# A change to a kernel

A Trainium2 kernel in raw Bass. Each change is traced through the code before it is run; then its result is given, and at the end why.

## The inputs

From the reference program:

~~~python
D_MODEL = 1024
BATCH = 1
SEQ = 512
DEPTH = 1
DEC_BATCH = 1
DEC_SEQ = 2048
PAST_LEN = 128
GRID_W = 64
GLA_HEADS = 4
GLA_DK = 64
GLA_DV = 128
GLA_LOWRANK = 16
GLA_TAU = 16.0
GLA_CHUNK = 64
NA_HEADS = 8
NA_DH = 64
NA_WIN_R = 8
NA_WIN_C = 16
NA_QBLOCK_C = 16
NA_BAND_C = 32
MIX_W = GLA_HEADS * GLA_DV + NA_HEADS * NA_DH
D_FF = 2816
CONV_W = 3
LN_EPS = 1e-5
RMS_EPS = 1e-6
DEEPNORM_ALPHA = (2.0 * DEPTH) ** 0.25
DEEPNORM_BETA = (8.0 * DEPTH) ** -0.25
IN_SIZES = (GLA_HEADS * GLA_DK, GLA_HEADS * GLA_DK, GLA_HEADS * GLA_DV, GLA_HEADS * GLA_DV,
            2 * GLA_LOWRANK, NA_HEADS * NA_DH, NA_HEADS * NA_DH, NA_HEADS * NA_DH)
IN_W = sum(IN_SIZES)
kernel_name = 'hymba_gla_natten_deepnorm_encoder'
_drawn_inputs = setup_inputs
def setup_inputs(seed: int = 0) -> dict:
    key = jax.random.key(seed)
    ks = jax.random.split(key, 24)
    nrm = lambda k, shape, scale: jax.random.normal(k, shape, jnp.float32) * scale
    gain = lambda k, shape: 1.0 + 0.02 * jax.random.normal(k, shape, jnp.float32)
    return {
        'x_prompt': nrm(ks[0], (BATCH, SEQ, D_MODEL), 1.0),
        'x_sample': nrm(ks[1], (DEC_BATCH, DEC_SEQ, D_MODEL), 1.0),
        'ln_in_g': gain(ks[2], (D_MODEL,)),
        'ln_in_b': nrm(ks[3], (D_MODEL,), 0.02),
        'w_in': nrm(ks[4], (DEPTH, D_MODEL, IN_W), D_MODEL ** -0.5),
        'gla_gate_w_fwd': nrm(ks[5], (DEPTH, GLA_LOWRANK, GLA_HEADS * GLA_DK), GLA_LOWRANK ** -0.5),
        'gla_gate_b_fwd': nrm(ks[6], (DEPTH, GLA_HEADS * GLA_DK), 0.1),
        'gla_gate_w_bwd': nrm(ks[7], (DEPTH, GLA_LOWRANK, GLA_HEADS * GLA_DK), GLA_LOWRANK ** -0.5),
        'gla_gate_b_bwd': nrm(ks[8], (DEPTH, GLA_HEADS * GLA_DK), 0.1),
        'gla_norm_g': gain(ks[9], (DEPTH, GLA_DV)),
        'na_rpb': nrm(ks[10], (DEPTH, NA_HEADS, 2 * NA_WIN_R - 1, 2 * NA_WIN_C - 1), 0.1),
        'w_out': nrm(ks[11], (DEPTH, MIX_W, D_MODEL), DEEPNORM_BETA * MIX_W ** -0.5),
        'ln1_g': gain(ks[12], (DEPTH, D_MODEL)),
        'ln1_b': nrm(ks[13], (DEPTH, D_MODEL), 0.02),
        'w_up': nrm(ks[14], (DEPTH, D_MODEL, 2 * D_FF), D_MODEL ** -0.5),
        'conv_w': nrm(ks[15], (DEPTH, CONV_W, 2 * D_FF), CONV_W ** -0.5),
        'conv_b': nrm(ks[16], (DEPTH, 2 * D_FF), 0.02),
        'w_down': nrm(ks[17], (DEPTH, D_FF, D_MODEL), DEEPNORM_BETA * D_FF ** -0.5),
        'ln2_g': gain(ks[18], (DEPTH, D_MODEL)),
        'ln2_b': nrm(ks[19], (DEPTH, D_MODEL), 0.02),
    }
def setup_inputs(seed=0):
    import zlib
    import numpy as np
    out = dict(_drawn_inputs(seed))
    spreads = {}
    factors = {'gla_gate_w_fwd': 3.559,
     'gla_gate_b_fwd': 8.0,
     'gla_gate_w_bwd': 3.74,
     'gla_gate_b_bwd': 8.0,
     'gla_norm_g': 8.0,
     'na_rpb': 8.0,
     'ln1_g': 2.77,
     'conv_b': 6.759,
     'ln2_g': 8.43,
     'ln2_b': 8.253,
     'ln1_b': 6.307}
    for name, (base, spread) in spreads.items():
        noise = np.random.default_rng([zlib.crc32(name.encode()), seed]).standard_normal(out[name].shape)
        drawn = base * np.exp(spread * noise) if base else spread * noise
        out[name] = __import__('jax').numpy.asarray(drawn.astype(out[name].dtype))
    for name, factor in factors.items():
        out[name] = (out[name] * factor).astype(out[name].dtype)
    return out
~~~

## The kernel

This version passes the check below. Parts that the changes do not touch are left out, as marked.

~~~python
from contextlib import ExitStack
import concourse.bass as bass
from concourse import mybir
import numpy as np
ALU = mybir.AluOpType
ACT = mybir.ActivationFunctionType
F32 = mybir.dt.float32
F32R = mybir.dt.float32r
I32 = mybir.dt.int32
AX_X = mybir.AxisListType.X
P = 128
D = 1024
# ... lines 13 to 18 left out
NT = TOK // P
# ... lines 20 to 22 left out
GRID_W, WIN_R, WIN_C, QB_C, BAND = 64, 8, 16, 16, 32
D_FF = 2816
FC = D_FF // P
# ... lines 26 to 38 left out
    eng.nop(nofuse=True)
def three_pass(pe, out, lhs, rhs, first, last, skip=False):
# ... lines 41 to 76 left out
    def sem(self, name):
        if self.cleared:
            return self.nc.alloc_semaphore(name=f"{self.stage}_{name}")
        self.sems.append(self.ctx.enter_context(self.nc.semaphore(f"{self.stage}_{name}")))
        return self.sems[-1]
# ... lines 82 to 105 left out
def project_gla(nc, shared, x, ln_g, ln_b, w_pass, w_lr, w_gate, b_gate, norm_g, ident_in, causal_in,
# ... lines 107 to 141 left out
    with nc.cleanup_on_exit(), ExitStack() as ctx:
        st = Store(nc, ctx, "front", cleared=True)
# ... lines 144 to 190 left out
        w_hi, w_lo = st.sem("w_hi"), st.sem("w_lo")
# ... lines 192 to 216 left out
        def need(eng, sem, value):
            if value > 0:
                eng.wait_ge(sem, value)
# ... lines 220 to 247 left out
        def _(sp):
# ... lines 249 to 286 left out
            def copy_bias(a, side):
                src = rpb_pad[side::2, ROWS_U - 1 - a:ROWS_U - 1 - a + BIAS_ROWS, :].rearrange("h (o r) x -> h o (r x)", o=1)
# ... lines 289 to 560 left out
        def _(dve):
# ... lines 562 to 627 left out
            def update(h, d, n):
                c, to = (fwd, bwd)[d][n]
                done, sums = ((fwd_step[h % 2], u_fwd), (bwd_step[h % 2], u_bwd))[d]
# ... lines 631 to 717 left out
        def _(pe):
# ... lines 719 to 729 left out
            def dense(n):
# ... lines 731 to 751 left out
                for u in range(UNITS):
                    part = slice(u * P, (u + 1) * P)
# ... lines 754 to 793 left out
            def scores(j, n):
# ... lines 795 to 798 left out
                for t in range(GT):
                    part = slice(t * P, (t + 1) * P)
# ... lines 801 to 804 left out
            def outputs(j, n):
# ... lines 806 to 816 left out
                for t in range(GT):
                    part = slice(t * P, (t + 1) * P)
# ... lines 819 to 856 left out
ROWS_U = BLK // GRID_W
# ... lines 858 to 860 left out
BIAS_ROWS, BIAS_COLS = 16, 48
# ... lines 862 to 870 left out
PARTS = ((8, 4, 12, 4), (20, 0, 16, 12), (36, 0, 12, 16), (0, 4, 8, 20))
# ... lines 872 to 889 left out
def natten(nc, shared, xt_s, w_pair, tok_v, rpb_rep, col_mask, row_mask, ident_in, mix_hi, mix_lo, w_out):
# ... lines 891 to 897 left out
    with nc.cleanup_on_exit(), ExitStack() as ctx:
        st = Store(nc, ctx, "near", cleared=True)
# ... lines 900 to 920 left out
        w_hi, w_lo = st.sem("w_hi"), st.sem("w_lo")
# ... lines 922 to 932 left out
        def need(eng, sem, value):
            if value > 0:
                eng.wait_ge(sem, value)
# ... lines 936 to 1022 left out
        def _(pool):
            def load_bias(p):
                need(pool, table_done, 6 * len(PARTS) * p)
                for a in range(ROWS_U):
                    base = rpb_rep[p, a]
                    src = bass.AP(tensor=base.tensor, offset=base.offset + QB_C - 1,
# ... lines 1029 to 1034 left out
            for p in range(PAIRS):
# ... lines 1036 to 1038 left out
                for i, (row, e0, n, after) in enumerate(PARTS):
                    if p:
                        pool.wait_ge(biased, 2 * ((p - 1) * JOBS + after))
                    done = (p * len(PARTS) + i) * 6
# ... lines 1043 to 1046 left out
                    for side in range(2):
                        for t in range(3):
                            part = table[:, side, t, row:row + n, :]
# ... lines 1050 to 1100 left out
        def _(dve):
# ... lines 1102 to 1107 left out
            def evict(n):
# ... lines 1109 to 1111 left out
                dve.tensor_tensor(q[:, 1, b, :].rearrange(order, b=NQB, c=QB_C),
                                  acc[:, (2 * B) % 3, :].rearrange("p (a b c) -> p a b c", b=NQB, c=QB_C),
                                  q[:, 0, b, :].bitcast(F32).rearrange(order, b=NQB, c=QB_C), ALU.subtract).then_inc(qk_lo, 1)
                dve.wait_ge(qk_hi, 2 * B + 2)
                dve.tensor_tensor(k[:, 1, b * BLK:(b + 1) * BLK], acc[:, (2 * B + 1) % 3, :],
                                  k[:, 0, b * BLK:(b + 1) * BLK].bitcast(F32), ALU.subtract).then_inc(qk_lo, 1)
            def add_bias(j):
# ... lines 1119 to 1124 left out
                for side in range(2):
                    bias_u = table[:, side, COL_TYPE[cb], row:row + groups * KG, :].rearrange("p r c -> p (r c)")
                    dve.tensor_tensor_reduce(s[:, j % N_S, side, :n], ps_s[:, side, :n], bias_u, 1.0, -3.0e38,
                                             ALU.add, ALU.max, mx[:, j % N_S, side:side + 1]).then_inc(biased, 1)
# ... lines 1129 to 1143 left out
            def out_lo(j):
# ... lines 1145 to 1147 left out
                dve.tensor_tensor(o[:, i % 2, 1, :].rearrange(view, b=NQB, c=QB_C),
                                  ps_o[:].rearrange("p (b a c) -> p b a c", b=NQB, c=QB_C),
                                  o[:, i % 2, 0, :].bitcast(F32).rearrange(view, b=NQB, c=QB_C), ALU.subtract).then_inc(o_lo, 1)
            for n in range(-1, STEPS):
# ... lines 1152 to 1164 left out
                if n == NSTEPS + 18:
                    dve.wait_ge(w_next_hi, 1)
                    dve.tensor_tensor(w_next[:, 0, 1], raw_next[:, 0], w_next[:, 0, 0].bitcast(F32),
                                      ALU.subtract).then_inc(w_next_lo, 1)
        @block.tensor
        def _(pe):
            def dense(n):
# ... lines 1172 to 1174 left out
                if n % PER_PASS < KC:
                    pe.wait_ge(w_lo, m + 1)
                xs = xr[:, n % N_XRING, 0, :], xr[:, n % N_XRING, 1, :]
                for u in range(2):
                    part = slice(u * P, (u + 1) * P)
# ... lines 1180 to 1233 left out
HALF = D // 2
# ... lines 1235 to 1238 left out
NSB, PHASES = 3, 7
# ... lines 1240 to 1246 left out
PASSES = tuple(tuple(range(c, min(c + 4, 16))) for c in range(0, 16, 4)) + ((16, 17, 18), (19, 20, 21))
LANES = 4
XQ, QUADS = 6, 6
FIRST_ORDER = (0, 2, 1, 3, 4, 5, 6)
OP_PHASE = (0, 2, 3, 6, 1, 5, 4)
PIECES = 2 * PHASES
# ... lines 1253 to 1255 left out
LAST_OPS = ("b11", "b21", "t2", "b22", "t3", "t1", "t4")
# ... lines 1257 to 1261 left out
YT = 4
KH = FC // 2
DOWN_W = ("b11", "b21", "t1", "b22", "t2", "t3", "t4")
# ... lines 1265 to 1274 stand in the diff
DBANK = (7, 3, 4, 5, 6)
DPAIRS = ((9, 8, 7, 6, 5), (4, 3, 2, 1, 0))
PER_PHASE = len(KSPAN) * DLANES
NVISIT = DHALVES * PHASES * PER_PHASE
AW = KSPAN[0][1] * P
def down_visits():
    out = []
    for half in range(DHALVES):
        for phase in range(PHASES):
# ... lines 1284 to 1288 left out
VISITS = down_visits()
# ... lines 1290 to 1292 left out
def phase_before(v):
    half, phase, _, l = VISITS[v]
# ... lines 1295 to 1297 left out
def mlp_tables():
# ... lines 1299 to 1303 left out
    items, sums, quads = [], [], []
    for q, cs in enumerate(PASSES):
# ... lines 1306 to 1309 left out
        for i in FIRST_ORDER if q == 0 else range(PHASES):
            for l, c in enumerate(cs):
                own = len(quads)
                if i != 1:
                    part = {0: (0, 0), 2: (0, 1), 3: (1, 1), 4: (0, 0), 5: (1, 1), 6: (0, 1)}[i]
# ... lines 1315 to 1317 left out
def trunk(nc, shared, xln, mix_hi, mix_lo, w_out, w_up, w_down, conv, ln1_g, ln1_b, ln2_g, ln2_b, ident_in,
          x1, xop, g_s, wop, y_all):
    steps, items, sums, quads = mlp_tables()
# ... lines 1321 to 1323 left out
    lanes_of = [len(PASSES[q]) for q, _, _ in steps]
# ... lines 1325 to 1335 left out
    for k, (q, l, _) in enumerate(sums):
        at = ("a", "b")[l // 2] if q == 0 else (3 * q - 1) * PHASES + (-2, -1)[l // 2]
        sum_at.setdefault(at, []).append(k)
    for k, (q, i, l, _) in enumerate(items):
# ... lines 1340 to 1345 left out
    for tag in tags:
        for k in sum_at.get(tag, []):
            combos.append(("sum", k))
            sum_no[k] = 2 * len(sum_no) + 2 + len(combo_no)
        for k in sched.get(tag, []):
            if items[k][1] in (3, 4, 6):
                combos.append(("item", k))
                combo_no[k] = 2 * len(sum_no) + 1 + len(combo_no)
    quad_order = []
# ... lines 1355 to 1362 stand in the diff
        for k in sum_at.get(tag, []):
            quad_order += [(tag, number) for number in sums[k][2]]
        for k in sched.get(tag, []):
            if items[k][1] != 1:
                quad_order.append((tag, items[k][3]))
    quad_at = {number: r for r, (_, number) in enumerate(quad_order)}
    w_order = {k: r for r, k in enumerate(k for tag in tags for k in sched.get(tag, []))}
    convs = [(s, l) for s in range(NSTEP_UP // PHASES) for l in range(len(PASSES[s // NSB]))]
    conv_no = {sl: k for k, sl in enumerate(convs)}
    raws, raws_of, lo_release = [], [], []
    for v in range(NVISIT):
        half, phase, g, l = visit_at(v)
# ... lines 1375 to 1380 left out
    for v in range(NVISIT):
        _, phase, g, _ = visit_at(v)
# ... lines 1383 to 1387 left out
    for v in range(NVISIT):
        _, _, g, l = visit_at(v)
        if l == DLANES - 1:
            done_of.append(("wd_used", KH * (v // PER_PHASE) + KSPAN[g][1]))
        else:
            lane_visits += 1
            done_of.append(("d_done", lane_visits))
    norm_at = {}
# ... lines 1396 to 1403 stand in the diff
    with ExitStack() as ctx:
        st = Store(nc, ctx, "trunk")
        ring, spare = shared.ring, shared.spare
        m, w_first, raw = shared.trunk()
        with ExitStack() as sooner:
            rows_f = sooner.enter_context(nc.sbuf_tensor("trunk_rows", [P, 8 * D], F32))
        w_rest = st.sb("w_rest", [P, KC - NW, 2, D], F32R)
        with ExitStack() as early:
            x1t = early.enter_context(nc.sbuf_tensor("trunk_x1t", [P, 3, KC, NMAX], F32))
# ... lines 1413 to 1424 left out
        s2_flat = s2[:].rearrange("p l n -> p (l n)")
# ... lines 1426 to 1452 left out
        w_combined, w_hi, w_lo = st.sem("w_combined"), st.sem("w_hi"), st.sem("w_lo")
        xq_in = [st.sem(f"xq_in_{i}") for i in range(XQ)]
        xq_used, ph_done = st.sem("xq_used"), st.sem("ph_done")
        act_read, dve_read = st.sem("act_read"), st.sem("dve_read")
# ... lines 1457 to 1464 stand in the diff
        wu_hi, wu_lo = st.sem("wu_hi"), st.sem("wu_lo")
        wd_used, d_done, d_read = st.sem("wd_used"), st.sem("d_done"), st.sem("d_read")
        x1_in = [st.sem(f"x1_in_{t}") for t in range(2 * DLANES)]
        y_stored = [st.sem(f"y_stored_{t}") for t in range(2 * DLANES)]
        block = ctx.enter_context(nc.Block())
        def need(eng, sem, value):
            if value > 0:
                eng.wait_ge(sem, value)
# ... lines 1473 to 1543 left out
        def quad_ready(eng, number):
            r = quad_at[number]
            eng.wait_ge(quad_in[r % QUADS], 16 * (r // QUADS + 1))
        def quad_of(number):
            return quad[:, quad_at[number] % QUADS, :]
# ... lines 1549 to 1559 left out
        def piece(number):
# ... lines 1561 to 1563 left out
            if sb < NSB - 1:
                slot, kc = ((first, low), (first, high), (second, low), (second, high), (second, low), (first, high),
                            (second, high))[o]
                phase = OP_PHASE[o]
            else:
                slot, kc = {"b11": (first, low), "b21": (first, high), "b22": (second, high), "t2": (first, low),
                            "t3": (second, low), "t1": (second, high), "t4": (first, high)}[LAST_OPS[o]]
                phase = {"b11": 0, "b21": 2, "b22": 6, "t2": 1, "t3": 3, "t1": 4, "t4": 5}[LAST_OPS[o]]
# ... lines 1572 to 1577 left out
        def piece_place_free(eng, number):
# ... lines 1579 to 1581 left out
            pair = pair_of(number)
            if pair < XQ // 2:
                eng.wait_ge(mixed, NT - 3 + pair)
# ... lines 1585 to 1603 stand in the diff
                at = 9 * D + j * D
                return ring[:, at:at + D]
            at = (j - 7) * D
            return w_rest[:].rearrange("p k a n -> p (k a n)")[:, at:at + D]
        def down_raw(u):
            j = u % WUNITS
            if j < 7:
                at = 9 * D + j * D + HALF
                return shared.ring_f[:, at:at + HALF]
            at = (j - 7) * D + HALF
            return rows_f[:, at:at + HALF]
        def down_w_free(eng, u):
            if u < WUNITS:
                phase = (u + 1) // LANES if u < 7 else (u - 7) // LANES + 2
                eng.wait_ge(xq_used, 4 * (LAST_SB + phase + 1))
            else:
                eng.wait_ge(wd_used, u - WUNITS + 1)
# ... lines 1621 to 1636 left out
        def raw_place(r):
# ... lines 1638 to 1640 left out
            at = DLANES * KH * P + (i - 4) * AW
            return x1t_flat[:, at:at + visit_width(raws[r][0])]
        def raw_ready(eng, r):
            eng.wait_ge(ra_in[r % RAWA], 16 * (r // RAWA + 1))
# ... lines 1645 to 1651 stand in the diff
                prior = raws[r - RAWA][0]
                op = DOWN_A[visit_at(prior)[1]]
                if op in ("s1", "s4"):
# ... lines 1655 to 1657 left out
        def unit_wait(eng, u):
            eng.wait_ge(wd_in[u % WUNITS], 16 * (u // WUNITS + 1))
        def first_units(n):
# ... lines 1661 to 1674 stand in the diff
            raw_free(eng, r)
            if v % (PHASES * PER_PHASE) == 0:
                last = LAST_S if half else LAST_S - 1
                for l in range(LANES):
                    eng.wait_ge(g_stored[l], 16 * sum(cl == l and cs <= last for cs, cl in convs))
            k0, k1 = (kh * KH + k for k in KSPAN[g])
# ... lines 1681 to 1698 left out
        def _(sp):
# ... lines 1700 to 1704 left out
            def load_m(T):
                t = T % TPB
                sp.wait_ge(mixed, T - TPB + 1)
                for hl, src in enumerate((mix_hi, mix_lo)):
                    sp.dma_start(m[:, t, hl].bitcast(F32),
                                 src.rearrange("(k p) n -> p k n", p=P)[:, :, rows_of(T)]).then_inc(mt_in[t], 16)
            def store_piece(number):
                sb, phase, _, j, _ = piece(number)
# ... lines 1713 to 1722 left out
            def load_quad(r):
                number = quad_order[r][1]
                c, (s, part), _, _ = quads[number]
                if r >= QUADS:
                    _, _, kind, k = quads[quad_order[r - QUADS][1]]
# ... lines 1728 to 1734 stand in the diff
                    sp.wait_ge(split_lo, KC - 1)
                if quads[number][2] == "down":
                    src = w_down[c + s * KH, :, part * HALF:(part + 1) * HALF]
                else:
                    src = w_up[2 * c + s, :, part * HALF:(part + 1) * HALF]
                sp.dma_start(quad[:, r % QUADS, :], src).then_inc(quad_in[r % QUADS], 16)
            def load_quads(tag, first=0, end=None):
                for r in [r for r, (at, _) in enumerate(quad_order) if at == tag][first:end]:
# ... lines 1743 to 1763 left out
            def load_w(u):
                phase, k = divmod(u, KH)
                op = DOWN_W[phase % PHASES]
# ... lines 1767 to 1779 stand in the diff
                                 src[kc * P:(kc + 1) * P, 0:BLK].rearrange("p (t n) -> p t n", n=P)).then_inc(m_in[kc], 16)
            for kc in range(NRAW, KC):
# ... lines 1782 to 1831 left out
        def _(pool):
# ... lines 1833 to 1835 left out
            def combine_x(sb):
                first, second = 2 * sb % 3, (2 * sb + 1) % 3
                n = SB_N[sb]
                b11, b12 = x1t[:, first, 0:4, 0:n], x1t[:, second, 0:4, 0:n]
                b21, b22 = x1t[:, first, 4:8, 0:n], x1t[:, second, 4:8, 0:n]
                done = PIECES * sb
                pool.wait_ge(x_copied, copied_by((6, 13)[sb]))
                pool.tensor_tensor(b12, b22, b12, ALU.subtract).then_inc(x_combined, 1)
                pool.wait_ge(xo_lo, done + 6)
                pool.wait_ge(x_combined, 4 * sb + 1)
                pool.tensor_tensor(b12, b12, b11, ALU.add).then_inc(x_combined, 1)
                pool.wait_ge(x_combined, 4 * sb + 2)
                pool.tensor_tensor(b21, b21, b12, ALU.subtract).then_inc(x_combined, 1)
                pool.wait_ge(xo_lo, done + 8)
                pool.tensor_tensor(b22, b22, b12, ALU.subtract).then_inc(x_combined, 1)
            def sum_w(k):
                q, l, own = sums[k]
                for number in own:
                    quad_ready(pool, number)
# ... lines 1855 to 1863 stand in the diff
                pool.tensor_tensor(s2[:, l, :], a21, a11, ALU.subtract).then_inc(w_combined, 1)
            def combine_w(k):
                q, i, l, own = items[k]
                if i not in (3, 4, 6):
                    return
                quad_ready(pool, own)
# ... lines 1870 to 1890 stand in the diff
                pool.wait_ge(silu_done, k + 1)
                pool.wait_ge(after_done, 2 * k + 2)
                pool.wait_ge(carried, k + 1)
                part = h[:, l, 1, 1:1 + n]
                pool.tensor_tensor(part, tt[:, k % 2, 0, 0:n], tt[:, k % 2, 1, 0:n], ALU.mult).then_inc(g_done, 1)
                pool.wait_ge(g_done, k + 1)
                a, b = OUT_OF_SB[SB_ORDER[s % NSB]]
                pool.dma_start(g_s[PASSES[s // NSB][l], :, a:b], part).then_inc(g_stored[l], 16)
            def products(n):
# ... lines 1900 to 1902 left out
                for l in ((0,), (1, 2), (3,))[n % PHASES]:
                    if l < len(PASSES[s // NSB]):
                        product(s, l)
            for T in range(NT):
                store_x1(T)
                if T in (7, 14):
                    combine_x((7, 14).index(T))
# ... lines 1910 to 1918 stand in the diff
                if n == 2:
# ... lines 1920 to 1927 stand in the diff
            pool.wait_ge(dve_read, len(dve_no))
            load_rows(pool, 0, 1)
# ... lines 1930 to 1932 left out
            for l in range(2):
                pool.wait_ge(g_stored[l], 16 * sum(cl == l for _, cl in convs))
# ... lines 1935 to 1938 left out
            pool.wait_ge(g_stored[2], 16 * sum(cl == 2 for _, cl in convs))
            pool.dma_start(gain2, ln2_g.partition_broadcast(P)).then_inc(gain2_in, 16)
            pool.dma_start(shift2, ln2_b.partition_broadcast(P)).then_inc(gain2_in, 16)
            for k, (v, row) in enumerate(norms):
                half, phase, _, l = visit_at(v)
# ... lines 1944 to 1953 left out
            for t in range(2 * DLANES):
                pool.wait_ge(y_stored[t], 16 * DHALVES)
        @block.scalar
        def _(act):
            def split(kc):
                need(act, raw_in[kc % NRAW], 16 * (kc // NRAW))
                act.activation(w_out_of(kc)[:, 0], raw[:, kc % NRAW], ACT.Copy).then_inc(split_hi, 1)
# ... lines 1961 to 1963 left out
            def turn_out(T):
                for half in range(2):
                    act.wait_ge(tr_done, 2 * T + half + 1)
                    src = ps[:, half if T >= NT - 2 else 6 + half, :].rearrange("p (c n) -> p c n", n=P)
                    for hf, at, of, n in copies(T):
                        if hf >= 3:
                            act.wait_ge(xo_lo, (PIECES - 2, PIECES, 2 * PIECES - 2)[hf - 3])
                        act.activation(x1t[:, hf % 3, half * 4:half * 4 + 4, at:at + n], src[:, :, of:of + n],
                                       ACT.Copy).then_inc(x_copied, 1)
            def piece_hi(number):
                sb, _, o, j, src = piece(number)
# ... lines 1975 to 1982 left out
                act.activation(piece_out(number)[:, :, 0, :], src, ACT.Copy).then_inc(xo_hi, 1)
            def item_hi(k):
# ... lines 1985 to 1992 left out
                act.activation(w_slot(i, l)[:, 0], source(k), ACT.Copy).then_inc(w_hi, 1)
            def take(n):
                q, sb, i = steps[n]
                for l in range(lanes_of[n]):
# ... lines 1997 to 2008 left out
                    act.activation(out, bank_of(n, l)[:, 0:nsb], ACT.Copy).then_inc(act_read, 1)
# ... lines 2010 to 2024 left out
            def convolve(n):
# ... lines 2026 to 2028 left out
                count = len(PASSES[s // NSB])
                for what, l in (((centre_tap, 0), (centre_tap, 1), (silu, 0)),
# ... lines 2031 to 2057 stand in the diff
                else:
                    act.wait_ge(a_comb, comb_by[v])
                a_free(act, v)
                act.activation(a_buf(v)[:, 0], a_source(v), ACT.Copy).then_inc(a_hi, 1)
            def unit_hi(u):
                unit_wait(act, u)
                w_of = down_w(u)
                act.activation(w_of[:, 0:HALF], down_raw(u), ACT.Copy).then_inc(wu_hi, 1)
# ... lines 2066 to 2088 left out
            for n in range(NSTEP_UP):
# ... lines 2090 to 2099 left out
                for k in sched.get(n, []):
                    if items[k][:2] == (0, 1):
                        item_hi(k)
                for number in range(*LATE_PIECES.get(n, (0, 0))):
                    piece_hi(number)
# ... lines 2105 to 2111 stand in the diff
                for u in first_units(n):
                    unit_hi(u)
            visit_hi(2)
# ... lines 2115 to 2137 left out
        def _(dve):
            def split(kc):
                dve.wait_ge(split_hi, kc)
                dve.tensor_tensor(w_out_of(kc)[:, 1], raw[:, kc % NRAW], w_out_of(kc)[:, 0].bitcast(F32),
                                  ALU.subtract).then_inc(split_lo, 1)
            def add_rows(t, half, src):
                part = y[:, t, half * HALF:(half + 1) * HALF]
                dve.scalar_tensor_tensor(part, part, ALPHA, src, ALU.mult, ALU.add).then_inc(added, 1)
            def tile_norm(k):
# ... lines 2147 to 2155 left out
                dve.scalar_tensor_tensor(rows, rows, agg[:, t, 0:1], gain, ALU.subtract, ALU.mult).then_inc(centred, 1)
# ... lines 2157 to 2160 left out
                dve.scalar_tensor_tensor(rows, rows, rstd[:, t:t + 1], shift, ALU.mult, ALU.add).then_inc(normed, 1)
# ... lines 2162 to 2169 left out
            def piece_lo(number):
                src, out = piece(number)[4], piece_out(number)
                dve.wait_ge(xo_hi, number + 1)
                dve.tensor_tensor(out[:, :, 1, :], src, out[:, :, 0, :].bitcast(F32), ALU.subtract).then_inc(xo_lo, 1)
# ... lines 2174 to 2177 left out
            def combine_first():
                b11, b12, _, b22 = last_blocks()
                dve.wait_ge(x_copied, copied_by(NT - 1))
                dve.tensor_tensor(b12, b22, b12, ALU.subtract).then_inc(x_combined, 1)
                dve.wait_ge(xo_lo, 30)
                dve.wait_ge(x_combined, 9)
                dve.tensor_tensor(b11, b12, b11, ALU.add).then_inc(x_combined, 1)
            def combine_late():
                b11, _, b21, b22 = last_blocks()
                dve.wait_ge(xo_lo, 36)
                dve.wait_ge(x_combined, 10)
                dve.tensor_tensor(b22, b22, b11, ALU.subtract).then_inc(x_combined, 1)
                dve.tensor_tensor(b21, b21, b11, ALU.subtract).then_inc(x_combined, 1)
            def item_lo(k):
                q, i, l, _ = items[k]
                dve.wait_ge(w_hi, w_order[k] + 1)
                dve.tensor_tensor(w_slot(i, l)[:, 1], source(k), w_slot(i, l)[:, 0].bitcast(F32),
                                  ALU.subtract).then_inc(w_lo, 1)
            def take(n):
# ... lines 2197 to 2199 left out
                for l in range(lanes_of[n]):
                    src = bank_of(n, l)[:, 0:nsb]
# ... lines 2202 to 2208 left out
                    elif i == 3:
                        if n >= PHASES:
                            s = n // PHASES
                            dve.wait_ge(g_stored[l], 16 * sum(cl == l and cs < s for cs, cl in convs))
# ... lines 2213 to 2223 left out
                    dve.tensor_tensor(out, src, other, ALU.add).then_inc(dve_read, 1)
# ... lines 2225 to 2250 left out
            def convolve(n):
                s = n // PHASES - 1
                if s < 0 or n % PHASES > 1:
                    return
# ... lines 2255 to 2264 stand in the diff
                    return
                for r in own:
                    raw_ready(dve, r)
# ... lines 2268 to 2270 left out
                if op == "s1":
                    if half:
                        dve.wait_ge(a_lo, VISIT_NO[half - 1, 4, g, l] + 1)
                    dve.tensor_tensor(total, block, raw_place(own[1]), ALU.add).then_inc(a_comb, 1)
                    return
                if op == "s4":
                    dve.wait_ge(a_lo, VISIT_NO[half, 2, g, l] + 1)
                    dve.tensor_tensor(total, total, raw_place(own[1]), ALU.subtract).then_inc(a_comb, 1)
                    dve.wait_ge(a_comb, comb_by[v] - 1)
# ... lines 2280 to 2286 stand in the diff
                dve.wait_ge(a_hi, v + 1)
                dve.tensor_tensor(a_buf(v)[:, 1], a_source(v), a_buf(v)[:, 0].bitcast(F32), ALU.subtract).then_inc(a_lo, 1)
            def visit_take(v):
                half, phase, g, l = visit_at(v)
                if g == 0:
                    return
                src = ps[:, DBANK[l], :]
                low, high = slice(0, HALF), slice(HALF, D)
                upper, lower = y_rows[2 * l], y_rows[2 * l + 1]
                visit_done(dve, v)
                if phase < 2:
                    for row in range(2):
                        dve.wait_ge(x1_in[2 * l + row], 16 * (half + 1))
                    for part in ((upper[:, high], lower[:, low], lower[:, high]) if phase == 0 else (upper[:, low],)):
                        dve.scalar_tensor_tensor(part, part, ALPHA, src, ALU.mult, ALU.add).then_inc(d_read, 1)
                    return
                dve.wait_ge(d_read, read_by[phase_before(v)])
                part = (lower[:, high], upper[:, high], upper[:, high], lower[:, high], lower[:, low])[phase - 2]
                dve.tensor_tensor(part, part, src, ALU.add).then_inc(d_read, 1)
            def down_norm(v, row):
# ... lines 2307 to 2318 left out
                dve.scalar_tensor_tensor(rows, rows, agg[:, t, 0:1], gain2, ALU.subtract, ALU.mult).then_inc(centred, 1)
# ... lines 2320 to 2323 left out
                dve.scalar_tensor_tensor(rows, rows, rstd[:, t:t + 1], shift2, ALU.mult, ALU.add).then_inc(normed, 1)
# ... lines 2325 to 2341 left out
            for n in range(NSTEP_UP):
# ... lines 2343 to 2353 left out
                for k in sched.get(n, []):
                    if items[k][:2] == (0, 1):
# ... lines 2356 to 2358 left out
                    if number == 35:
                        combine_late()
# ... lines 2361 to 2368 stand in the diff
                for u in first_units(n):
                    unit_lo(u)
# ... lines 2371 to 2394 left out
        def _(pe):
# ... lines 2396 to 2432 left out
            def phase(n):
                q, sb, i = steps[n]
                nsb = SB_N[sb]
                for kc in range(4):
# ... lines 2437 to 2442 left out
                    for l in range(lanes_of[n]):
                        if kc == 0:
                            bank_free(n, l)
                            if n // PHASES % NSB == 0:
                                pe.wait_ge(w_lo, w_order[item_no[q, i, l]] + 1)
# ... lines 2448 to 2457 left out
            def visit(v):
                _, phase, g, l = visit_at(v)
                bank = DBANK[l]
                pe.wait_ge(a_lo, v + 1)
                if g == 0:
                    if v < DLANES:
                        prior = max(n for n in range(NSTEP_UP) if group_of[n] == bank // LANES and lanes_of[n] > bank % LANES)
                        if steps[prior][2] in (0, 2):
                            pe.wait_ge(act_read, act_no[prior, bank % LANES])
                        else:
                            pe.wait_ge(dve_read, dve_no[prior, bank % LANES])
                    else:
                        pe.wait_ge(d_read, read_by[phase_before(v)])
                a_of = a_buf(v)
                k0, k1 = KSPAN[g]
# ... lines 2473 to 2482 stand in the diff
                    mm = three_pass(pe, ps[:, bank, :], (a_of[:, 0, cols], a_of[:, 1, cols]),
                                    (w_of[:, 0, :], w_of[:, 1, :]), k == 0 and fresh, k == KH - 1, not fresh)
                    if l == DLANES - 1:
                        mm.then_inc(wd_used, 1)
                    elif k == k1 - 1:
# ... lines 2488 to 2511 left out
def encoder(nc, a, y_all):
    def scratch(name, *shape):
        return nc.dram_tensor(name, shape, F32).ap()
    xln, x1 = scratch("xln", TOK, D), scratch("x1", TOK, D)
    xt_s, qk_s = scratch("xt_s", NBLK, KC, P, 2, BLK), scratch("qk_s", GLA_H, P, TOK)
    lr_s, kq_s = scratch("lr_s", 4 * LOWRANK, TOK), scratch("kq_s", GLA_H, NBLK, P, 2, BLK)
    tok_v, tok_g, tok_nv = (scratch(n, TOK, UNITS * P) for n in ("tok_v", "tok_g", "tok_nv"))
# ... lines 2519 to 2525 stand in the diff
                    a["gla_norm_g"], a["ident"], a["causal"], a["rpb_pad"], xln, xt_s, qk_s, lr_s, kq_s,
                    tok_v, tok_g, tok_nv, rpb_rep, mix_hi, mix_lo)
        natten(nc, shared, xt_s, a["w_pair"], tok_nv, rpb_rep, a["col_mask"], a["row_mask"], a["ident"], mix_hi, mix_lo,
               a["w_out"])
        trunk(nc, shared, xln, mix_hi, mix_lo, a["w_out"], a["w_up"], a["w_down"], a["conv"],
              a["ln1_g"], a["ln1_b"], a["ln2_g"], a["ln2_b"], a["ident"], x1, xop, g_s, wop, y_all)
def layouts(x_prompt, x_sample, ln_in_g, ln_in_b, w_in, gla_gate_w_fwd, gla_gate_b_fwd, gla_gate_w_bwd,
            gla_gate_b_bwd, gla_norm_g, na_rpb, w_out, ln1_g, ln1_b, w_up, conv_w, conv_b, w_down, ln2_g, ln2_b):
# ... lines 2534 to 2536 left out
    cut = np.cumsum([GLA_H * DK, GLA_H * DK, GLA_H * DV, GLA_H * DV, 2 * LOWRANK, NA_H * DH, NA_H * DH])
    gq, gk, gv, gg, glr, nq, nk, nv = np.split(w, cut, axis=1)
    by_head = np.stack([gq.reshape(D, GLA_H, DK), gk.reshape(D, GLA_H, DK)], axis=2).reshape(D, UNITS * P)
    half = GLA_H * DV // 2
# ... lines 2541 to 2582 left out
~~~

## The check

Each version is built for the chip and then run in the instruction-level simulator with its race detector on. The run must end, and the outputs must be finite and agree with the reference within bounds. A version can fail by a data race, a semaphore race, a deadlock, NaN or inf, wrong values, a read of memory that it has not written, or a refusal by the build. The simulator fills memory that was never written with NaN and refuses most reads of bytes that still belong to an earlier tile.

## Change 1, to the kernel above

~~~diff
--- before.py
+++ after.py
@@ -1265,10 +1265,8 @@
 DOWN_A = ("a11", "a12", "s1", "s4", "s2", "s3", "a22")
 RAW_W = {"b11": (0, 0), "b21": (1, 0), "b22": (1, 1)}
 ROW_DONE = {4: 0, 6: 1}
-EMITS = ("t3", "t2", "t4", "t1")
-NE = len(EMITS)
-EMIT_AT = ((0, 1), (1, 3), (3, 4))
-EMIT_NARROW = ((0, 1), (1, 2), (2, 3), (3, 4))
+SUMS = ("t3", "t2", "t4", "t1")
+NE = len(SUMS)
 CHUNK_TAGS = (6, 9, 25, 29, 46, 50, 67, 71, 88, 109, 113)
 KSPAN = ((0, 6), (6, 11))
 DLANES, DHALVES, WUNITS, ABUFS, RAWA = 5, 2, 13, 6, 8
@@ -1355,8 +1353,7 @@
     chunk_quads = []
     for c in range(KH):
         chunk_quads.append([len(quads) + j for j in range(4)])
-        quads += [(c, (1, 1), "down", NE * c + 4), (c, (0, 1), "down", NE * c + 4), (c, (0, 0), "down", NE * c + 2),
-                  (c, (1, 0), "down", NE * c + 3)]
+        quads += [(c, part, "down", 16 * NE * (c + 1)) for part in ((1, 1), (0, 1), (0, 0), (1, 0))]
     for tag in tags:
         if tag in CHUNK_TAGS:
             quad_order += [(tag, number) for number in chunk_quads[CHUNK_TAGS.index(tag)]]
@@ -1396,8 +1393,6 @@
     for v, row in norms:
         half, phase, _, l = visit_at(v)
         norm_at[v + 1 + (l if (half, phase) != (DHALVES - 1, PHASES - 1) else 0)] = (v, row)
-    raw_units = [u for u in range(DHALVES * PHASES * KH) if DOWN_W[u // KH % PHASES] in RAW_W]
-    raw_unit_no = {u: k for k, u in enumerate(raw_units)}
     norm_no = {vr: k for k, vr in enumerate(norms)}
     LAST_S = NSTEP_UP // PHASES - 1
     LAST_SB = LAST_S * PHASES
@@ -1457,8 +1452,7 @@
         tt_done, before_done, after_done = st.sem("tt_done"), st.sem("before_done"), st.sem("after_done")
         carried, silu_done, g_done = st.sem("carried"), st.sem("silu_done"), st.sem("g_done")
         g_stored = [st.sem(f"g_stored_{l}") for l in range(LANES)]
-        wd_combined, wd_hi, wd_lo = st.sem("wd_combined"), st.sem("wd_hi"), st.sem("wd_lo")
-        wd_stored = [st.sem(f"wd_stored_{i}") for i in range(2)]
+        wd_combined, wd_stored = st.sem("wd_combined"), st.sem("wd_stored")
         wd_in = [st.sem(f"wd_in_{i}") for i in range(WUNITS)]
         ra_in = [st.sem(f"ra_in_{i}") for i in range(RAWA)]
         a_comb, a_hi, a_lo = st.sem("a_comb"), st.sem("a_hi"), st.sem("a_lo")
@@ -1585,19 +1579,6 @@
                 return
             eng.wait_ge(xr_stored[pair % (XQ // 2)], 16 * (pair // (XQ // 2)))
             eng.wait_ge(xq_used, 2 * (pair - XQ // 2) + 2)
-        def emit_of(number):
-            c, e = divmod(number, NE)
-            quad_no = chunk_quads[c][{"t3": 1, "t2": 1, "t4": 3, "t1": 0}[EMITS[e]]]
-            return c, e, quad_no, s2_flat[:, number % 2 * D:(number % 2 + 1) * D]
-        def emit_spans(c):
-            return EMIT_AT if lanes_of[CHUNK_TAGS[c]] == LANES else EMIT_NARROW
-        def emits_at(n):
-            c, step = chunk_step(n)
-            if c is not None:
-                return [NE * c + e for e in range(*emit_spans(c)[step])]
-            return []
-        def chunk_step(n):
-            return next(((c, n - tag) for c, tag in enumerate(CHUNK_TAGS) if tag <= n < tag + len(emit_spans(c))), (None, None))
         def down_w(u):
             j = u % WUNITS
             if j < 7:
@@ -1645,7 +1626,7 @@
         def raw_free(eng, r):
             if r < 4:
                 eng.wait_ge(w_lo, len(items))
-                eng.wait_ge(wd_lo, NE * KH)
+                eng.wait_ge(wd_stored, 16 * NE * KH)
             elif r < RAWA:
                 eng.wait_ge(xq_used, 4 * NSTEP_UP)
             else:
@@ -1661,14 +1642,19 @@
             return range(*{LAST_SB + 4: (0, 3), LAST_SB + 5: (3, 7), LAST_SB + 6: (7, KH)}.get(n, (0, 0)))
         def units_at(v):
             half, phase, g, l = visit_at(v)
-            if (half, phase) == (DHALVES - 1, PHASES - 1) or l not in (1, 2, 3):
+            last = (DHALVES * PHASES - 1) * KH + KSPAN[1][0]
+            if (half, phase) == (DHALVES - 1, PHASES - 1):
+                return range(last + 2, last + KH - KSPAN[1][0]) if (g, l) == (0, 0) else []
+            if (half, phase, g, l) == (DHALVES - 1, PHASES - 2, 1, DLANES - 1):
+                return range(last, last + 2)
+            if l not in (1, 2, 3):
                 return []
             at = half * PHASES + phase + g
             k0, k1 = KSPAN[1 - g]
             units = [at * KH + k for k in range(k0, k1)]
             if (half, phase, g) == (0, 0, 0):
                 return []
-            return [u for u in units[2 * l - 2:2 * l] if u in raw_unit_no]
+            return units[2 * l - 2:2 * l]
         def load_raw(eng, r):
             v, pair, kh, row = raws[r]
             half, _, g, _ = visit_at(v)
@@ -1728,7 +1714,7 @@
                     if kind == "sum":
                         sp.wait_ge(w_combined, sum_no[k])
                     elif kind == "down":
-                        sp.wait_ge(wd_lo, k)
+                        sp.wait_ge(wd_stored, k)
                     else:
                         sp.wait_ge(w_lo, w_order[k] + 1)
                 else:
@@ -1767,13 +1753,12 @@
                 down_w_free(sp, u)
                 if op in RAW_W:
                     s, part = RAW_W[op]
-                    sp.dma_start(down_raw(u),
-                                 w_down[s * KH + k, :, part * HALF:(part + 1) * HALF]).then_inc(wd_in[u % WUNITS], 16)
-                    return
-                if u == 2 * KH:
-                    for i in range(2):
-                        sp.wait_ge(wd_stored[i], 16 * len(range(i, NE * KH, 2)))
-                sp.dma_start(down_w(u).bitcast(F32), wop[EMITS.index(op), k]).then_inc(wd_in[u % WUNITS], 16)
+                    src = w_down[s * KH + k, :, part * HALF:(part + 1) * HALF]
+                else:
+                    src = wop[SUMS.index(op), k]
+                    if u == 2 * KH:
+                        sp.wait_ge(wd_stored, 16 * NE * KH)
+                sp.dma_start(down_raw(u), src).then_inc(wd_in[u % WUNITS], 16)
             for kc in range(M_EARLY, KC):
                 for hl, src in enumerate((mix_hi, mix_lo)):
                     sp.dma_start(m[:, :, hl, kc, :].bitcast(F32),
@@ -1855,9 +1840,6 @@
                 if q:
                     pool.wait_ge(w_lo, w_order[item_no[q - 1, 1, l]] + 1)
                     pool.wait_ge(w_combined, combo_no[item_no[q - 1, 6, l]])
-                    for i in range(2):
-                        emitted = sum(NE for tag in CHUNK_TAGS if tag < (3 * q - 1) * PHASES)
-                        pool.wait_ge(wd_stored[i], 16 * len(range(i, emitted, 2)))
                 a21, a22, a11 = (quad_of(number) for number in own)
                 pool.tensor_tensor(a21, a21, a22, ALU.add).then_inc(w_combined, 1)
                 pool.wait_ge(w_combined, sum_no[k] - 1)
@@ -1870,21 +1852,17 @@
                 pool.wait_ge(w_combined, sum_no[first_sum[q, l]])
                 a = quad_of(own)
                 pool.tensor_tensor(a, a, s2[:, l, :], ALU.add if i == 4 else ALU.subtract).then_inc(w_combined, 1)
-            def combine_down(c, step):
+            def combine_down(c):
                 b22, b12, b11, b21 = (quad_of(number) for number in chunk_quads[c])
-                if step == 0:
-                    quad_ready(pool, chunk_quads[c][0])
-                    quad_ready(pool, chunk_quads[c][1])
-                    pool.tensor_tensor(b12, b22, b12, ALU.subtract).then_inc(wd_combined, 1)
-                elif step == 1:
-                    quad_ready(pool, chunk_quads[c][2])
-                    pool.wait_ge(wd_lo, NE * c + 1)
-                    pool.wait_ge(wd_combined, 4 * c + 1)
-                    pool.tensor_tensor(b12, b12, b11, ALU.add).then_inc(wd_combined, 1)
-                    quad_ready(pool, chunk_quads[c][3])
-                    pool.wait_ge(wd_combined, 4 * c + 2)
-                    pool.tensor_tensor(b21, b21, b12, ALU.subtract).then_inc(wd_combined, 1)
-                    pool.tensor_tensor(b22, b22, b12, ALU.subtract).then_inc(wd_combined, 1)
+                for number in chunk_quads[c]:
+                    quad_ready(pool, number)
+                for i, (out, a, b, op) in enumerate(((b12, b22, b12, ALU.subtract), (b11, b12, b11, ALU.add),
+                                                     (b21, b21, b11, ALU.subtract), (b22, b22, b11, ALU.subtract))):
+                    need(pool, wd_combined, NE * c + i if i in (1, 2) else 0)
+                    pool.tensor_tensor(out, a, b, op).then_inc(wd_combined, 1)
+                for i, out in enumerate((b12, b11, b21, b22)):
+                    pool.wait_ge(wd_combined, NE * c + i + 1)
+                    pool.dma_start(wop[i, c], out).then_inc(wd_stored, 16)
             def product(s, l):
                 c, n, _, _ = conv_spans(SB_ORDER[s % NSB])
                 k = conv_no[s, l]
@@ -1910,9 +1888,8 @@
                 for k in sum_at.get({5: "a", 6: "b"}.get(T), []):
                     sum_w(k)
             for n in range(NSTEP_UP):
-                c, step = chunk_step(n)
-                if c is not None:
-                    combine_down(c, step)
+                if n in CHUNK_TAGS:
+                    combine_down(CHUNK_TAGS.index(n))
                 products(n)
                 for k in sum_at.get(n, []):
                     sum_w(k)
@@ -1920,8 +1897,7 @@
                     pool.wait_ge(x_combined, 10)
                 for k in sched.get(n, []):
                     combine_w(k)
-            for i in range(2):
-                pool.wait_ge(wd_stored[i], 16 * len(range(i, NE * KH, 2)))
+            pool.wait_ge(w_lo, len(items))
             load_rows(pool, 0, 0)
             pool.wait_ge(xq_used, 4 * (LAST_SB + 4))
             load_rows(pool, 0, 2)
@@ -2031,27 +2007,6 @@
                                 ((centre_tap, 2), (silu, 1), (centre_tap, 3)), ((silu, 2), (silu, 3)))[n % PHASES]:
                     if l < count:
                         what(s, l)
-            def emit_hi(number):
-                c, e, quad_no, out = emit_of(number)
-                act.wait_ge(wd_combined, 4 * c + e + 1)
-                if e == 0:
-                    q = sum((3 * q - 1) * PHASES < CHUNK_TAGS[c] for q in range(len(PASSES))) - 1
-                    done = max(k for k, it in enumerate(items) if it[0] == q)
-                    act.wait_ge(w_lo, w_order[done] + 1)
-                need(act, wd_stored[number % 2], 16 * (number // 2))
-                act.activation(out[:, 0:HALF].bitcast(F32R), quad_of(quad_no), ACT.Copy).then_inc(wd_hi, 1)
-            def store_emit(number):
-                c, e, _, out = emit_of(number)
-                act.wait_ge(wd_lo, number + 1)
-                act.dma_start(wop[e, c], out).then_inc(wd_stored[number % 2], 16)
-            def emits(n):
-                numbers = emits_at(n)
-                for j, number in enumerate(numbers):
-                    emit_hi(number)
-                    if j:
-                        store_emit(number - 1)
-                if numbers:
-                    store_emit(numbers[-1])
             def visit_hi(v):
                 if DOWN_A[visit_at(v)[1]] in ("a11", "a12", "a22"):
                     raw_ready(act, raws_of[v][0])
@@ -2105,7 +2060,6 @@
                 for k in sched.get(n, []):
                     if items[k][:2] != (0, 1):
                         item_hi(k)
-                emits(n)
                 if n == NSTEP_UP - 1:
                     visit_hi(0)
                     visit_hi(1)
@@ -2255,10 +2209,6 @@
                 for l in ((0, 1), (2, 3))[n % PHASES]:
                     if l < len(PASSES[s // NSB]):
                         convolve_lane(s, l)
-            def emit_lo(number):
-                _, _, quad_no, out = emit_of(number)
-                dve.wait_ge(wd_hi, number + 1)
-                dve.tensor_tensor(out[:, HALF:D].bitcast(F32R), quad_of(quad_no), out[:, 0:HALF], ALU.subtract).then_inc(wd_lo, 1)
             def visit_combine(v):
                 op, own = DOWN_A[visit_at(v)[1]], raws_of[v]
                 if op not in ("s1", "s4", "s3"):
@@ -2280,7 +2230,7 @@
                 dve.tensor_tensor(block, block, total, ALU.subtract).then_inc(a_comb, 1)
             def unit_lo(u):
                 w_of = down_w(u)
-                dve.wait_ge(wu_hi, raw_unit_no[u] + 1)
+                dve.wait_ge(wu_hi, u + 1)
                 dve.tensor_tensor(w_of[:, HALF:D], down_raw(u), w_of[:, 0:HALF].bitcast(F32),
                                   ALU.subtract).then_inc(wu_lo, 1)
             def visit_lo(v):
@@ -2361,8 +2311,6 @@
                 for k in sched.get(n, []):
                     if items[k][:2] != (0, 1):
                         item_lo(k)
-                for number in emits_at(n):
-                    emit_lo(number)
                 if n == NSTEP_UP - 1:
                     visit_lo(0)
                     visit_lo(1)
@@ -2473,10 +2421,7 @@
                 for k in range(k0, k1):
                     u = KH * (v // PER_PHASE) + k
                     if l == 0:
-                        if u in raw_unit_no:
-                            pe.wait_ge(wu_lo, raw_unit_no[u] + 1)
-                        else:
-                            unit_wait(pe, u)
+                        pe.wait_ge(wu_lo, u + 1)
                     cols = slice((k - k0) * P, (k - k0 + 1) * P)
                     w_of = down_w(u).rearrange("p (a n) -> p a n", a=2)
                     fresh = phase in (0, 2, 4)
@@ -2519,7 +2464,7 @@
     rpb_rep = scratch("rpb_rep", PAIRS, ROWS_U, QB_C, 2 * BIAS_ROWS * RPB_C)
     mix_hi, mix_lo = scratch("mix_hi", D, TOK), scratch("mix_lo", D, TOK)
     xop, g_s = scratch("xop", NSB, PHASES, P, 2 * 4 * NMAX), scratch("g_s", FC, P, TOK)
-    wop = scratch("wop", NE, KH, P, 2 * HALF)
+    wop = scratch("wop", NE, KH, P, HALF)
     with ExitStack() as ctx:
         shared = Shared(nc, ctx)
         project_gla(nc, shared, a["x"], a["ln_in_g"], a["ln_in_b"], a["w_pass"], a["w_lr"], a["w_gate"], a["b_gate"],
~~~

### Trace

1. Hunks in order.
 - Constants: `EMITS` becomes `SUMS`, same order; the emit spans go.
 - `quads` "down" entries: the release value becomes `16 * NE * (c + 1)`.
 - `raw_units` and `raw_unit_no` go.
 - Semaphores: `wd_hi`, `wd_lo` and the `wd_stored` pair become one `wd_stored`.
 - The emit helpers, which staged through `s2_flat`, go.
 - `raw_free`: `wd_lo` becomes `wd_stored`.
 - `units_at`: every unit is now split, with new cases for the last phase.
 - `load_quad`: the "down" release waits on `wd_stored`.
 - `load_w`: sums are loaded at HALF width into `down_raw`.
 - `sum_w` loses its `wd_stored` waits.
 - `combine_down` now computes in one step and stores from pool.
 - Pool tail: the wait before `load_rows` becomes `w_lo`.
 - Act and DVE emits go; `unit_lo` and PE `visit` count by `u`.
 - `wop` is halved to HALF.

2. Values in `combine_down`. The list runs b12 = b22 - b12 (t3), b11 = b12 + b11 (t2), b21 = b21 - b11 (t4), b22 = b22 - b11 (t1). The removed code had t3 and t2 both in b12, then b21 - t2 and b22 - t2, so the algebra is unchanged. Stores go to `wop[i, c]` for outs (b12, b11, b21, b22), that is t3, t2, t4, t1, which is `SUMS`. The reader takes `wop[SUMS.index(op), k]`. The indices match.

3. Is each operand ready on pool? All four quads pass `quad_ready`. For c=0: op 0 has no wait, op 1 waits `wd_combined` 1, op 2 waits 2. Op 3 has none, but b11 is complete at count 2, and op 0's read of b22 is complete at 1. Stores wait 1, 2, 3, 4. For c=10 the values are 41 to 44. Only pool increments `wd_combined`, and the Trainium skill gives GpSimd a strict FIFO queue with each core keeping its own partitions, so count 3 follows from op 2. The operands are SBUF fp32 and pool already issues DMAs.

4. Can one `wd_stored` mix increments of different chunks? The skill's DMA page warns that two in-flight DMAs sharing a semaphore can satisfy a partial count early.
 - The waits ask only for 64(c+1): 64 for c=0, 384 for c=5, 704 for c=10. At 64(c+1) every store of chunks 0..c must be complete, unless a later chunk's store is already in flight.
 - Let chunk c sit at r = p..p+3 in `quad_order`. The load at r = p+6 waits 64(c+1). The next chunk's fourth quad is at r at least p+7, loaded later on the same SP queue.
 - `combine_down(c+1)` waits for all four quads before anything, so its stores come after chunk c's are complete. Closed for every c.

5. Quad slot reuse: the load overwriting any chunk-c slot waits for all four stores, so neither the in-place ops nor the DMA reads remain open. `raw_free` for r < 4 now waits 704 plus `w_lo` at `len(items)`. Its first-four placement line is left out; 4 * 768 = 3072 = 6 * 512 fits the quad buffer, and all quad readers are then finished.

6. Were the removed `wd_stored` waits in `sum_w` guarding something else? They protected `s2` from emit stores that read the staging. No emit writes or reads `s2` now. The remaining waits, `w_lo` and `w_combined` of the previous pass's item 6, guard the reads of `s2`. At the tail, pool waits `w_lo` at `len(items)`; each item's low follows its high. The line in `item_hi` that waits for the combine is left out, but pool itself issued every combine, and a low result for a combined item is later than its combine. The new wait suffices for `s2`.

7. Does pool stall in a cycle? At step 29 it waits for the chunk's quads 2 and 3, earlier than before, when they were needed at step 30. Their slots are those of r - 6, quads of earlier tags, released by work of earlier steps. The chunk stands first in its tag. SP's `load_quads` calls are left out; printed lines show no dependency on pool's step 29. Act and DVE no longer wait for chunk sums, which removes edges.

8. DRAM `wop`: stores write 44 blocks. SP's first sum unit is u = 22 (phase 2, "t1"), where it waits 704. Later sum loads follow on the same SP queue. Read after write is closed.

9. Is `unit_hi` ordered 0, 1, 2, … as `wu_hi >= u + 1` demands?
 - First steps give 0..2, 3..6, 7..10.
 - Visit (0,0,0) returns none. (0,0,1): at = 1, KSPAN[0], giving 11,12 / 13,14 / 15,16. (0,1,0): at = 1, units 17,18 / 19,20 / 21.
 - (0,6,1): at = 7, units 77..82. 
 - (1,5,1): at = 13, units 143..148; then l=4 gives `last` = 13*11+6 = 149, so 149,150. (1,6,0,0) gives 151..153. Total 154 = 14*11.
 PE needs 149..153 only at (1,6,1,0). No gap or duplicate.

10. Can the late units hang? Load u waits `wd_used` u - 12. Units 149 and 150 need 137 and 138, that is units 136 and 137, used in (1,5,0,4), five visits earlier. Unit 153 needs 141, unit 140 at (1,5,1,4), one visit before (1,6,0,0). That visit's A operand is prepared earlier, since act starts visits ahead (`visit_hi(0)`, 1, 2 already stand before the loop). At (0,1,0,3), unit 21 needs `wd_used` 9, unit 8 in (0,0,1,4), also earlier. The SP loop interleaving is left out; ordinary phases with raw units already used this formula.

11. Bytes of a unit: DMA writes `down_raw`, the upper HALF; act writes the lower HALF; `unit_lo` overwrites the upper HALF in place at the same addresses. Was the previous occupant read? `down_w_free` waits for the last lane's matmul, and the skill says matmuls complete in program order. Widths agree: `wop[.., k]` is [P, 512] and so is `down_raw`.

12. Weighing: no certain fault found. The riskiest access is the quad slot overwritten after asynchronous pool stores, closed by `sp.wait_ge(wd_stored, k)` with k = 64(c+1). Remaining doubt lies in the hidden SP ordering and any hidden use of removed names. A pass is the forecast.

Verdict before the run: it passes the check (chance of passing: 83 in 100).

### Result

The version passed the check. It also gave the right result on a Trainium2 chip.

## Why change 1 passed

A near version deadlocked:

~~~text
DeadlockException: Deadlock detected!
simulate(): machine quiescent with 36 timeline(s) still parked — deadlock:
  core 0 I-18758: parked on SemWait { wait: SyncWait { sync_type: semaphore, id: 135, ant_name: Some("trunk_normed"), wait_mode: sem_ge_imm, wait_value: Some(36), wait_reg: None }, receive_overhead_ns: 8 }
  core 0 I-21483: parked on SemWait { wait: SyncWait { sync_type: semaphore, id: 131, ant_name: Some("trunk_var_done"), wait_mode: sem_ge_imm, wait_value: Some(36), wait_reg: None }, receive_overhead_ns: 8 }
[cut]
~~~

From that version to this one:

~~~diff
--- before.py
+++ after.py
@@ -1643,5 +1643,10 @@
         def units_at(v):
             half, phase, g, l = visit_at(v)
-            if (half, phase) == (DHALVES - 1, PHASES - 1) or l not in (1, 2, 3):
+            last = (DHALVES * PHASES - 1) * KH + KSPAN[1][0]
+            if (half, phase) == (DHALVES - 1, PHASES - 1):
+                return range(last + 2, last + KH - KSPAN[1][0]) if (g, l) == (0, 0) else []
+            if (half, phase, g, l) == (DHALVES - 1, PHASES - 2, 1, DLANES - 1):
+                return range(last, last + 2)
+            if l not in (1, 2, 3):
                 return []
             at = half * PHASES + phase + g
~~~

The place most easily broken is `units_at`. In the starting kernel the sums arrived already split: PE used `unit_wait(pe, u)` for them, and the filter `if u in raw_unit_no` dropped them. The last phase uses `DOWN_W[6]`, "t4", a sum, so returning `[]` throughout that phase was harmless there.

The change makes PE wait `pe.wait_ge(wu_lo, u + 1)` for every unit, so each of the 14 × 11 = 154 units must be split, in order. With `at` = 13, units 143 to 148 fall to visit (1, 5, 1), but 149 to 153 would fall to (1, 6, 0), where the near version still returned `[]`. By the code, `wu_lo` then ends at 149, while PE at (1, 6, 1, 0) asks for 150 for unit 149, forever.

The two new returns give 149 and 150 at (1, 5, 1, 4), and 151 to 153 at (1, 6, 0, 0).

The near version's message prints waits on `trunk_normed` and `trunk_var_done` at 36. These are likely the norms stranded behind PE; the PE wait itself lies in the cut part. The differing lines add nothing but those five units.

The rule, that a count must be reached by scheduled increments, comes from the code. The simulator and the chip run both came out right.

The trace in hindsight. The forecast was right. Step 9 decided it: it lists the late units as 149, 150 and then 151 to 153, totals 154, and finds no gap, which is exactly what the near version lacked. Step 12 ranked the quad-slot overwrite as riskier; the near run does not bear on that.

Step 6 is wrong in one detail: it ties both remaining waits of `sum_w` to item 6, but by `w_order[item_no[q - 1, 1, l]]` the `w_lo` wait is on the previous pass's item 1, and only the `w_combined` wait is on item 6. Step 7 does not say whose work releases those slots: `load_quad` also releases sum and chunk quads, by pool's `w_combined` and `wd_stored`, and the left-out schedule does not show which kind stands six places before a chunk's quads. Neither point changes the verdict.

Steps 4 and 7 rest on left-out `load_quads` calls, step 5 on a left-out placement line and the quad buffer's size, step 6 on left-out parts of `item_hi`, and step 10 on the left-out visit loops. The passing runs settle the open doubts for this build: the SP ordering did not hang, and no removed name was still needed.

To carry over. When a change widens a per-unit wait from some units to all, recount the schedule that produces the increments over its first and last phases, including early returns that were harmless only because those units were exempt.
